# Second-chunk attention scores computed two heads at a time over three PSUM banks

A Trainium2 kernel in raw Bass, reviewed for correctness before it was run.

## The reference

~~~python
import math
import jax, jax.numpy as jnp
from jax import lax
import numpy as np
D_MODEL = 1024
BATCH = 1
SEQ = 256
DEPTH = 2
N_MIXERS = 2
N_SSM_LAYERS = (DEPTH + 1) // 2
N_ATTN_LAYERS = DEPTH // 2
RMS_EPS = 1e-6
SSM_GROUP = 16
SSM_GROUPS = D_MODEL // SSM_GROUP
SSM_STATE = 64
STEP_MIN = 1e-3
STEP_MAX = 1e-1
ATTN_HEAD_DIM = 64
ATTN_HEADS = D_MODEL // ATTN_HEAD_DIM
DILATED_GROUPS = ((128, 1), (512, 4), (2048, 16))
N_DIL_GROUPS = len(DILATED_GROUPS)
QKV_COLS = N_DIL_GROUPS * 3 * ATTN_HEADS * ATTN_HEAD_DIM
ATTN_BLOCK = 128
ROPE_THETA = 10000.0
PEER_HEADS = 8
PEER_N_KEYS = 128
PEER_N_EXPERTS = PEER_N_KEYS * PEER_N_KEYS
PEER_KEY_DIM = 256
PEER_HALF = PEER_KEY_DIM // 2
PEER_TOPK = 16
PEER_CHUNK = 128
kernel_name = "hybrid_s5_dilated_attn_peer"
def rms_norm(x, g):
    xf = x.astype(jnp.float32)
    y = xf * lax.rsqrt(jnp.mean(xf * xf, axis=-1, keepdims=True) + RMS_EPS)
    return (y * g.astype(jnp.float32)).astype(x.dtype)
def _complex_affine_combine(left, right):
    a1r, a1i, b1r, b1i = left
    a2r, a2i, b2r, b2i = right
    ar = a2r * a1r - a2i * a1i
    ai = a2r * a1i + a2i * a1r
    br = a2r * b1r - a2i * b1i + b2r
    bi = a2r * b1i + a2i * b1r + b2i
    return (ar, ai, br, bi)
def s5_mixer(h, lam_re, lam_im, log_step, b_re, b_im, c_re, c_im, d_skip, w_glu):
    f32 = jnp.float32
    bsz, seq, _ = h.shape
    u = h.astype(f32).reshape(bsz, seq, SSM_GROUPS, SSM_GROUP)
    lam_re = lam_re.astype(f32)
    lam_im = lam_im.astype(f32)
    step = jnp.exp(log_step.astype(f32))[:, None]
    mag = jnp.exp(lam_re * step)
    lb_re = mag * jnp.cos(lam_im * step)
    lb_im = mag * jnp.sin(lam_im * step)
    den = lam_re * lam_re + lam_im * lam_im
    num_re = lb_re - 1.0
    coef_re = (num_re * lam_re + lb_im * lam_im) / den
    coef_im = (lb_im * lam_re - num_re * lam_im) / den
    b_re = b_re.astype(f32)
    b_im = b_im.astype(f32)
    bb_re = coef_re[..., None] * b_re - coef_im[..., None] * b_im
    bb_im = coef_re[..., None] * b_im + coef_im[..., None] * b_re
    bu_re = jnp.einsum('blgh,gph->lbgp', u, bb_re)
    bu_im = jnp.einsum('blgh,gph->lbgp', u, bb_im)
    a_re = jnp.broadcast_to(lb_re, (seq, 1, SSM_GROUPS, SSM_STATE))
    a_im = jnp.broadcast_to(lb_im, (seq, 1, SSM_GROUPS, SSM_STATE))
    _, _, s_re, s_im = lax.associative_scan(_complex_affine_combine,
                                            (a_re, a_im, bu_re, bu_im), axis=0)
    y = (jnp.einsum('lbgp,ghp->blgh', s_re, c_re.astype(f32))
         - jnp.einsum('lbgp,ghp->blgh', s_im, c_im.astype(f32)))
    y = y.reshape(bsz, seq, D_MODEL) + d_skip.astype(f32) * h.astype(f32)
    y = jax.nn.gelu(y).astype(h.dtype)
    z = y @ w_glu
    val, gate = jnp.split(z, 2, axis=-1)
    return val * jax.nn.sigmoid(gate)
def rope(x, positions):
    dh = x.shape[-1]
    half = dh // 2
    inv = ROPE_THETA ** (-jnp.arange(half, dtype=jnp.float32) / half)
    ang = positions.astype(jnp.float32)[:, None] * inv[None, :]
    cos = jnp.cos(ang)[None, :, None, :]
    sin = jnp.sin(ang)[None, :, None, :]
    xf = x.astype(jnp.float32)
    x1, x2 = xf[..., :half], xf[..., half:]
    return jnp.concatenate([x1 * cos - x2 * sin, x2 * cos + x1 * sin], axis=-1).astype(x.dtype)
def dilated_window_attention(q, k, v, dilation, window):
    bsz, seq, nh, dh = q.shape
    m_len = seq // dilation
    c = min(ATTN_BLOCK, m_len)
    nblk = m_len // c
    steps = window // dilation
    def to_residues(t):
        return t.reshape(bsz, m_len, dilation, nh, dh).transpose(0, 2, 1, 3, 4)
    def band(t):
        tp = jnp.pad(t, ((0, 0), (0, 0), (c, 0), (0, 0), (0, 0)))
        tb = tp.reshape(bsz, dilation, nblk + 1, c, nh, dh)
        return jnp.concatenate([tb[:, :, :-1], tb[:, :, 1:]], axis=3)
    qb = to_residues(q).reshape(bsz, dilation, nblk, c, nh, dh)
    kb = band(to_residues(k))
    vb = band(to_residues(v))
    s = jnp.einsum('bdnqhe,bdnkhe->bdnhqk', qb, kb).astype(jnp.float32) * (dh ** -0.5)
    qi = jnp.arange(c)[:, None]
    ki = jnp.arange(2 * c)[None, :]
    dist = qi + c - ki
    blk = jnp.arange(nblk)[:, None, None]
    valid = (dist >= 0) & (dist <= steps) & (blk * c + ki - c >= 0)
    s = jnp.where(valid[:, None], s, -1e30)
    smax = jnp.max(s, axis=-1, keepdims=True)
    e = jnp.exp(s - smax)
    den = jnp.sum(e, axis=-1, keepdims=True)
    p = (e / den).astype(v.dtype)
    lse = smax[..., 0] + jnp.log(den[..., 0])
    o = jnp.einsum('bdnhqk,bdnkhe->bdnqhe', p, vb)
    o = o.transpose(0, 2, 3, 1, 4, 5).reshape(bsz, seq, nh, dh)
    lse = lse.transpose(0, 2, 4, 1, 3).reshape(bsz, seq, nh)
    return o, lse
def dilated_attention_mixer(h, w_qkv, w_o):
    bsz, seq, _ = h.shape
    qkv = (h @ w_qkv).reshape(bsz, seq, N_DIL_GROUPS, 3, ATTN_HEADS, ATTN_HEAD_DIM)
    pos = jnp.arange(seq)
    outs, lses = [], []
    for g, (window, dilation) in enumerate(DILATED_GROUPS):
        q = rope(qkv[:, :, g, 0], pos)
        k = rope(qkv[:, :, g, 1], pos)
        v = qkv[:, :, g, 2]
        o, lse = dilated_window_attention(q, k, v, dilation, window)
        outs.append(o)
        lses.append(lse)
    wts = jax.nn.softmax(jnp.stack(lses, axis=0), axis=0).astype(h.dtype)
    o = jnp.einsum('gblh,gblhe->blhe', wts, jnp.stack(outs, axis=0))
    return o.reshape(bsz, seq, ATTN_HEADS * ATTN_HEAD_DIM) @ w_o
def peer_ffn(h, w_q, sub_keys, u_tab, v_tab):
    bsz, seq, d = h.shape
    q = (h @ w_q).reshape(bsz, seq, PEER_HEADS, 2, PEER_HALF)
    s = jnp.einsum('blhpe,hpne->blhpn', q, sub_keys).astype(jnp.float32)
    s_top, i_top = lax.top_k(s, PEER_TOPK)
    cand = (s_top[..., 0, :, None] + s_top[..., 1, None, :]).reshape(bsz, seq, PEER_HEADS, -1)
    cand_idx = (i_top[..., 0, :, None] * PEER_N_KEYS + i_top[..., 1, None, :]).reshape(
        bsz, seq, PEER_HEADS, -1)
    best, pos = lax.top_k(cand, PEER_TOPK)
    idx = jnp.take_along_axis(cand_idx, pos, axis=-1)
    gate = jax.nn.softmax(best, axis=-1).astype(h.dtype)
    ntok = bsz * seq
    nchunk = ntok // PEER_CHUNK
    kk = PEER_HEADS * PEER_TOPK
    h_c = h.reshape(nchunk, PEER_CHUNK, d)
    i_c = idx.reshape(nchunk, PEER_CHUNK, kk)
    g_c = gate.reshape(nchunk, PEER_CHUNK, kk)
    def chunk_fn(args):
        hc, ic, gc = args
        act = jnp.einsum('cd,ckd->ck', hc, u_tab[ic])
        return jnp.einsum('ck,ckd->cd', gc * jax.nn.gelu(act), v_tab[ic])
    out = lax.map(chunk_fn, (h_c, i_c, g_c))
    return out.reshape(bsz, seq, d)
def setup_inputs(seed: int = 0) -> dict:
    key = jax.random.key(seed)
    ks = jax.random.split(key, 20)
    f32 = jnp.float32
    nrm = jax.random.normal
    nA, nB = N_SSM_LAYERS, N_ATTN_LAYERS
    G, P, H = SSM_GROUPS, SSM_STATE, SSM_GROUP
    x = nrm(ks[0], (BATCH, SEQ, D_MODEL), f32)
    norm_mix = 1.0 + 0.02 * nrm(ks[1], (DEPTH, D_MODEL), f32)
    norm_ffn = 1.0 + 0.02 * nrm(ks[2], (DEPTH, D_MODEL), f32)
    norm_final = 1.0 + 0.02 * nrm(ks[3], (D_MODEL,), f32)
    s5_lam_re = -0.5 + 0.01 * nrm(ks[4], (nA, G, P), f32)
    s5_lam_im = jnp.pi * jnp.arange(P, dtype=f32) + 0.01 * nrm(ks[5], (nA, G, P), f32)
    s5_log_step = jax.random.uniform(ks[6], (nA, G), f32,
                                     minval=math.log(STEP_MIN), maxval=math.log(STEP_MAX))
    s5_b_re = nrm(ks[7], (nA, G, P, H), f32) * (2 * H) ** -0.5
    s5_b_im = nrm(ks[8], (nA, G, P, H), f32) * (2 * H) ** -0.5
    s5_c_re = nrm(ks[9], (nA, G, H, P), f32) * (2 * P) ** -0.5
    s5_c_im = nrm(ks[10], (nA, G, H, P), f32) * (2 * P) ** -0.5
    s5_d = nrm(ks[11], (nA, D_MODEL), f32)
    s5_w_glu = nrm(ks[12], (nA, D_MODEL, 2 * D_MODEL), f32) * D_MODEL ** -0.5
    attn_w_qkv = nrm(ks[13], (nB, D_MODEL, QKV_COLS), f32) * D_MODEL ** -0.5
    attn_w_o = nrm(ks[14], (nB, ATTN_HEADS * ATTN_HEAD_DIM, D_MODEL), f32) * (
        ATTN_HEADS * ATTN_HEAD_DIM) ** -0.5
    peer_w_q = nrm(ks[15], (DEPTH, D_MODEL, PEER_HEADS * PEER_KEY_DIM), f32) * D_MODEL ** -0.5
    peer_sub_keys = nrm(ks[16], (DEPTH, PEER_HEADS, 2, PEER_N_KEYS, PEER_HALF), f32) * PEER_HALF ** -0.5
    peer_u = nrm(ks[17], (DEPTH, PEER_N_EXPERTS, D_MODEL), f32) * D_MODEL ** -0.5
    peer_v = nrm(ks[18], (DEPTH, PEER_N_EXPERTS, D_MODEL), f32) * PEER_HEADS ** -0.5
    return {"x": x, "norm_mix": norm_mix, "norm_ffn": norm_ffn, "norm_final": norm_final,
            "s5_lam_re": s5_lam_re, "s5_lam_im": s5_lam_im, "s5_log_step": s5_log_step,
            "s5_b_re": s5_b_re, "s5_b_im": s5_b_im, "s5_c_re": s5_c_re, "s5_c_im": s5_c_im,
            "s5_d": s5_d, "s5_w_glu": s5_w_glu, "attn_w_qkv": attn_w_qkv, "attn_w_o": attn_w_o,
            "peer_w_q": peer_w_q, "peer_sub_keys": peer_sub_keys, "peer_u": peer_u,
            "peer_v": peer_v}
def reference(x, norm_mix, norm_ffn, norm_final, s5_lam_re, s5_lam_im, s5_log_step,
              s5_b_re, s5_b_im, s5_c_re, s5_c_im, s5_d, s5_w_glu, attn_w_qkv, attn_w_o,
              peer_w_q, peer_sub_keys, peer_u, peer_v):
    for i in range(DEPTH):
        h = rms_norm(x, norm_mix[i])
        j = i // N_MIXERS
        if i % N_MIXERS == 0:
            mix = s5_mixer(h, s5_lam_re[j], s5_lam_im[j], s5_log_step[j], s5_b_re[j],
                           s5_b_im[j], s5_c_re[j], s5_c_im[j], s5_d[j], s5_w_glu[j])
        else:
            mix = dilated_attention_mixer(h, attn_w_qkv[j], attn_w_o[j])
        x = x + mix
        h = rms_norm(x, norm_ffn[i])
        x = x + peer_ffn(h, peer_w_q[i], peer_sub_keys[i], peer_u[i], peer_v[i])
    return rms_norm(x, norm_final)
_drawn_inputs = setup_inputs
def setup_inputs(seed=0):
    import zlib
    import numpy as np
    out = dict(_drawn_inputs(seed))
    spreads = {}
    factors = {}
    for name, (base, spread) in spreads.items():
        noise = np.random.default_rng([zlib.crc32(name.encode()), seed]).standard_normal(out[name].shape)
        drawn = base * np.exp(spread * noise) if base else spread * noise
        out[name] = __import__('jax').numpy.asarray(drawn.astype(out[name].dtype))
    for name, factor in factors.items():
        out[name] = (out[name] * factor).astype(out[name].dtype)
    return out
~~~

## The kernel before

This version passed the check below.

Parts that the change does not touch are left out, as marked.

~~~python
from collections import namedtuple
from contextlib import ExitStack
import numpy as np
import concourse.bass as bass
from concourse import mybir
F32 = mybir.dt.float32
U32 = mybir.dt.uint32
ALU = mybir.AluOpType
ACT = mybir.ActivationFunctionType
AX = mybir.AxisListType
P = 128
D = 1024
SEQ = 256
NC = SEQ // P
KT = D // P
EPS = 1e-6
GROUPS, STATE, GH = 64, 64, 16
PAIRS = GROUPS // 2
PPT = PAIRS // KT
HEADS, DH = 16, 64
DILATED = ((128, 1), (512, 4), (2048, 16))
NG = len(DILATED)
PH, NKEYS, TOPK = 8, 128, 16
QUARTERS = 4
QH, QHP = PH // QUARTERS, 2 * PH // QUARTERS
QSTEPS = QH * TOPK
HP = 2 * PH
STEPS = PH * TOPK
RING = 8
PAIRS_G = STEPS // 2
QUAD = 4
TG = P // QUAD
QUADS = STEPS // QUAD
QPQ = QUADS // QUARTERS
BLOCK = 512
NH = HEADS // 2
NEG = -3.0e38
MASKED = -8.0e30
TWO_PI = 6.283185
HALF_PI = 1.5707963
ROUND = 12582912.0
# ... lines 42 to 44 left out
C_ID, C_RAMP, C_IOTA, C_COS, C_SIN, C_REP, C_ALL = 0, 128, 256, 272, 400, 528, 656
M_AT = (0, NG * P)
M_ALL = NG * P + NG * 2 * P
A_WORDS = 15872
# ... lines 49 to 55 left out
def build(nc, x, gains, lam, b_in, c_out, d_skip, w_glu, w_qkv, w_o, w_q, keys, experts, consts,
          masks, out):
    ctx = ExitStack()
    with ctx:
        def sb(name, shape, dt=F32):
            return ctx.enter_context(nc.sbuf_tensor(name, shape, dt))
        def sem(name):
            return ctx.enter_context(nc.semaphore(name))
        X = sb("X", [P, NC, D])
        H = sb("H", [P, D])
# ... lines 66 to 79 left out
        S = sb("S", [P, 2, 2, TG])
# ... lines 81 to 90 left out
        ps = ctx.enter_context(nc.psum_tensor("ps", [P, 8, 512], F32))
# ... lines 92 to 95 left out
        own = con[:, C_REP:C_REP + TG]
        def banks(a, b):
            return ps[:, a:b, :].rearrange("p b n -> p (b n)")
        def view(t, at, *shape):
# ... lines 100 to 110 left out
        WB = view(area, 8192, KT, 2, P)
        CW = view(area, 10240, PAIRS, 2, 32)
# ... lines 113 to 116 left out
        MG = [view(area, 12288 + 512 * i, PPT, P) for i in (4, 5)]
        ZR, ZI = [view(hflat, 512 * i, PPT, P) for i in range(2)]
# ... lines 119 to 130 left out
        def top_k_places(small, big):
            best, pos, posi, posj = [view(small, 192 + 32 * i, QH, TOPK) for i in range(4)]
            return TopK(stop=view(small, 0, QHP, TOPK), itop=view(small, 64, QHP, TOPK).bitcast(U32),
                        itopf=view(small, 128, QHP, TOPK), best=best, pos=pos.bitcast(U32),
                        posi=posi.bitcast(U32), posj=posj.bitcast(U32),
# ... lines 136 to 144 left out
        def top_k_at(ph, i):
            return late_places if ph == 0 and i >= 2 else places
        MS = view(qs, 0, PPT, P)
        K0 = view(area, 0, NG, 8, P)
        V0 = view(area, 3072, NG, D)
        K1 = view(area, 6144, NG, 4, P)
        V1 = view(area, 7680, NG, BLOCK)
        QT = view(area, 9216, NG, 4, P)
        RA = view(area, 10752, BLOCK)
        RB = view(area, 11264, BLOCK)
        RR = [view(area, 11776 + BLOCK * i, BLOCK) for i in range(2)]
        SS = [view(area, 10752 + 768 * i, 768) for i in range(2)]
        PT = [view(area, 12288 + 768 * i, 768) for i in range(2)]
        mask = view(area, 13824, 2 * NG * P)
        O = view(area, 14592, D)
        ring = view(ringmem, 0, RING, 2 * D)
        Hodd = view(area, 6144, 2, D)
        def hrep(phase, j):
            return Hodd[:, j, :] if phase % 2 and j < 2 else Hrep[:, j, :]
        x_in = [sem(f"x_in{c}") for c in range(NC)]
        con_in = sem("con_in")
# ... lines 166 to 202 left out
        zi_ready = sem("zi_ready")
        z0_ready = sem("z0_ready")
        pool_prod = sem("pool_prod")
        ms_ready = sem("ms_ready")
        scanned = sem("scanned")
        cw_ready = sem("cw_ready")
        bu_ready = sem("bu_ready")
        bu_used = sem("bu_used")
        prod_ready = sem("prod_ready")
        y_ready = sem("y_ready")
        y_open = sem("y_open")
        y_base = sem("y_base")
        y_gelu = sem("y_gelu")
        sig_ready = sem("sig_ready")
        glu_done = sem("glu_done")
        q_copied = sem("q_copied")
        first_q = sem("first_q")
        score_done = sem("score_done")
        score_copied = sem("score_copied")
        best_ready = sem("best_ready")
        gate_exp = sem("gate_exp")
        sel_ready = sem("sel_ready")
        idx_ready = sem("idx_ready")
        first_rows = sem("first_rows")
        h_spread = sem("h_spread")
        hrep_ready = sem("hrep_ready")
        landed = [sem(f"landed{i}") for i in range(RING)]
        dots_ready = sem("dots_ready")
        gelu_ready = sem("gelu_ready")
        gated = sem("gated")
        s_ready = sem("s_ready")
        v_pe = sem("v_pe")
        peer_done = sem("peer_done")
        acc_roped = sem("acc_roped")
        acc_v = sem("acc_v")
        roped = sem("roped")
        qk_turned = sem("qk_turned")
        qk_copied = sem("qk_copied")
        s_done = sem("s_done")
        s_masked = sem("s_masked")
        nmx_ready = sem("nmx_ready")
        p_ready = sem("p_ready")
        p_turned = sem("p_turned")
        pT_copied = sem("pT_copied")
        pv_done = sem("pv_done")
        o_scaled = sem("o_scaled")
        o_turned = sem("o_turned")
        oT_ready = sem("oT_ready")
        wo_done = sem("wo_done")
        out_ready = sem("out_ready")
        out_done = sem("out_done")
        block = ctx.enter_context(nc.Block())
        class Gather:
            def __init__(self, slot):
                self.slot, self.done = slot, 0
            def at(self, phase, n):
                if phase is None:
                    return
                end = STEPS * phase + 2 * min(n, PAIRS_G)
                while self.done < end:
                    self.slot(self.done)
                    self.done += 1
        def event(ph, i, heads=(0, QH)):
            if ph == 0 and i == 0:
                return heads[1]
            last_phase = ph == 2 * NC - 1 and (i > 0 or heads[1] > 1)
            return QUARTERS * ph + i + 2 + last_phase
        FIRST = [(0, 0, (h, h + 1)) for h in range(QH)]
        LAST = [(2 * NC - 1, 0, (h, h + 1)) for h in range(QH)]
        BANKS0 = (5, 6, 7, 4)
        PARTS0_AT = (4, 5, 6, 7, 9, 13, 17, 21, 25, 27, 30, 34)
        S5_AT = 10, 14, 19, 23, 28, 32, 37, 41, 46
        ON_POOL = {5: 1, 6: 1}
        ACT_TURNS = 3
        SPREAD_TO = (2, 3, 2, 3, 2, 3, 4, 2)
        SPREAD_BEHIND = (None, None, 0, 1, 2, 3, None, 4)
        TOPK_PARTS = 4
        GLU_AT, NORM1_AT, WQ_AT = 46, 51, 54
        QKV_AT = 3, 27
        PARTS_AT = (1, 3, 4, 5, 7, 8, 9, 10, 11, 13, 14, 15)
        HEADS_AT = 17
        HALF_AT = 21
        WO_AT = 49
        HEAD_PARTS = (58, 58, 59, 59), (60, 60, 61, 61)
        HEAD_GATE = 59, 61
        LATE_AT = None, (1, 2, 4), (6, 8, 10), (14, 16, 18)
        LAST_PARTS = (None, None, None, None, 5, 7, 9, 11, 14, 17, 20, 23, 25, 28, 31, 34)
        LAST_NORM = 40
        @block.sync
        def _(sp):
            def load_gain(n):
                which = n % 2
                sp.dma_start(gains_at[which][:, :],
                             gains[n:n + 1, :].to_broadcast([P, D])).then_inc(gain_in[which], 16)
            def load_keys(layer):
                sp.dma_start(keysT[:, :, :], keys[layer]).then_inc(keys_in, 16)
            sp.dma_start(small[:, 0:3, :], lam).then_inc(lam_in, 16)
            sp.dma_start(con[:, 0:C_IOTA], consts[:, 0:C_IOTA]).then_inc(ramp_in, 16)
            sp.dma_start(X[:, 0, :], x[0:P, :]).then_inc(x_in[0], 16)
            load_gain(0)
            sp.dma_start(WB.rearrange("p a b c -> p (a b c)"), b_in).then_inc(wb_in, 16)
            sp.dma_start(craw[:, :, :, :], c_out).then_inc(craw_in, 16)
            sp.dma_start(con[:, C_IOTA:C_ALL], consts[:, C_IOTA:C_ALL]).then_inc(con_in, 16)
            sp.dma_start(skip[:, :], d_skip).then_inc(skip_in, 16)
            sp.dma_start(X[:, 1, :], x[P:2 * P, :]).then_inc(x_in[1], 16)
            def weights(layer, c, first, last):
                for i in range(first, last):
                    n = item(layer, c, i)
                    if layer == 0:
                        src = w_glu[i] if i < WQ0 else w_q[0, i - WQ0]
                    elif i < WO:
                        src = w_qkv[i]
                    elif i < WQ1:
                        src = w_o[i - WO]
                    else:
                        src = w_q[1, i - WQ1]
                    if n == 1:
                        sp.wait_ge(glu_used, 2)
                    if n >= 2:
                        sp.wait_ge(w_used, n - 1)
                    sp.dma_start(wt[:, n % 2].rearrange("p k n -> p (k n)"), src).then_inc(w_in[n % 2], 16)
            def next_gain(e, n):
                sp.wait_ge(normed, e + 1)
# ... lines 326 to 340 left out
            for c in range(NC):
                weights(1, c, 0, 8)
                sp.wait_ge(score_done, event(1 + c, QUARTERS - 1))
                if c == 0:
                    load_keys(1)
                n = NG * P * (c + 1)
                sp.dma_start(mask[:, 0:n], masks[:, M_AT[c]:M_AT[c] + n]).then_inc(mask_in, 16)
                weights(1, c, 8, ITEMS1)
            next_gain(norm_event(1, 1, 0), 4)
# ... lines 350 to 354 left out
        def _(pe):
            def slot(s):
                u, second = divmod(s, 2)
                if not second:
                    return
                phase, at = divmod(s, STEPS)
                n, j = divmod(at, QUAD)
                pe.wait_ge(s_ready, u + 1)
                if n == 0 and phase:
                    pe.wait_ge(peer_done, phase)
                for half in range(2):
                    for i in range(2):
                        t = j - 1 + i
                        last = pe.matmul(ps[TG * t:TG * (t + 1), half, :], S[:, u % 2, i, :],
                                         ring[:, (2 * u + i) % RING, D + half * 512:D + (half + 1) * 512],
                                         start=(n == 0), stop=(n == QUADS - 1), skip_group_check=True)
                last.then_inc(v_pe, 1)
            g = Gather(slot)
            def spread_block(phase, u, bank, behind):
                j, half = divmod(u, 2)
                rows_j = slice(TG * j, TG * (j + 1))
                if behind is not None:
                    pe.wait_ge(hrep_ready, 2 * QUAD * phase + behind + 1)
                pe.matmul(ps[:, bank, :], rep[rows_j, :], H[rows_j, half * 512:(half + 1) * 512],
                          start=True, stop=True, skip_group_check=True).then_inc(h_spread, 1)
            def spread_first():
                pe.wait_ge(normed, norm_event(0, 0, 1) + 1)
                for u in range(2 * QUAD):
                    spread_block(0, u, u % 4, u - 4 if u >= 4 else None)
            def spread_next(phase, blocks):
                for u in blocks:
# ... lines 386 to 498 left out
            def s5_y(c, k):
                u = KT * c + k
                pe.wait_ge(prod_ready, u + 1)
                if c == 0 and k in ON_POOL:
                    pe.wait_ge(pool_prod, k - min(ON_POOL) + 1)
                if k == 0 and c == 0:
                    pe.wait_ge(cw_ready, 4)
                pe.wait_ge(y_base, u + 1)
                p1, p2, p3, p4 = (Q1, Q2, Q3, Q4) if c == 0 else (P1, P2, P3, P4)
                for i, (w, m) in enumerate(((0, p1), (0, p3), (1, p2), (1, p4))):
                    for q in range(PPT):
                        last = pe.matmul(ps[32 * q:32 * (q + 1), 2, 0:P],
                                         CW[:, PPT * k + q, w, :], m[:, q, :],
                                         start=False, stop=(i == 3),
                                         skip_group_check=True)
                last.then_inc(y_ready, 1)
            def glu_first(k):
                pe.wait_ge(y_gelu, k + 1)
                for i in (2, 0, 3, 1):
                    if k == 0:
                        pe.wait_ge(glu_in[i], 16)
                    if i == 1:
                        if k + 1 < KT:
                            pe.wait_ge(y_base, k + 2)
                        last = pe.matmul(ps[:, 2, P:512], gT[:, k, :], wglu[1][:, k, 0:384], start=False,
                                         stop=(k == KT - 1), skip_group_check=True)
                        if k == KT - 1:
                            last = glu_rest(k)
                    else:
                        bank = (3, None, 0, 1)[i]
                        last = pe.matmul(ps[:, bank, :], gT[:, k, :], wglu[i][:, k, :], start=(k == 0),
                                         stop=(k == KT - 1), skip_group_check=True)
                    if k == KT - 1:
                        last.then_inc(glu_used, 1)
            def glu_rest(k):
                return pe.matmul(ps[:, 4, 0:P], gT[:, k, :], wglu[1][:, k, 384:512], start=(k == 0),
                                 stop=(k == KT - 1), skip_group_check=True)
            def first_scores():
                e = norm_event(0, 0, 1)
                turn_halves(H, e, 1)
                pe.wait_ge(half_copied, 2)
                def score(count, bank, i, parts=(0, 1, 2, 3)):
                    pe.wait_ge(q_copied, count)
                    for m in parts:
                        last = pe.matmul(ps[:, bank, m * P:(m + 1) * P], qT[:, i % 2, m, :],
                                         keysT[:, QHP * i + m, :], start=True, stop=True,
                                         skip_group_check=True)
                    last.then_inc(score_done, 1)
                project_turned(item(0, 0, WQ0), 4, e, parts=(0, 1), done=first_q)
# ... lines 548 to 564 left out
            def layer0(gphase, c):
                e = norm_event(0, c, 0)
                if c == 0:
                    turn_halves(H, e, 0)
                    pe.wait_ge(half_copied, 1)
                    pe.wait_ge(wb_in, 16)
                else:
                    turn(H, e)
                    g.at(gphase, S5_AT[0])
                    pe.wait_ge(hT_ready, e + 1)
                    pe.wait_ge(best_ready, event(0, 1))
                    pe.wait_ge(score_copied, 1)
                s5_bu(c, 0)
                open_y()
                for k in range(KT):
                    g.at(gphase, S5_AT[k] + (1 if k else 2))
                    if k + 1 < KT:
                        s5_bu(c, k + 1)
                    g.at(gphase, S5_AT[k] + (2 if k else 3))
                    if c == 0 and k == KT - 1:
                        pe.wait_ge(bu_used, KT)
                        for n in range(k - 1):
                            glu_rest(n)
                    if c == 0 and k:
                        glu_first(k - 1)
                    if c == 0 and k == KT - 1:
                        glu_rest(k - 1)
                    s5_y(c, k)
                if c == 0:
                    glu_first(KT - 1)
                    first_scores()
                    return
                for i in range(4):
                    g.at(gphase, GLU_AT + i)
                    if i == 0:
                        pe.wait_ge(y_gelu, KT * (c + 1))
                    project(item(0, c, GLU + i), 4 + i, gT)
                peer_scores(gphase, 0, c, NORM1_AT, WQ_AT)
            def attn_turn(n):
                m = 2 * (n // 3) + n % 3
                pe.wait_ge(roped, m + 1)
                if m >= 2:
                    pe.wait_ge(qk_copied, m - 1)
                for j in range(4):
                    last = pe.transpose(ps[:, 4 + m % 2, j * P:(j + 1) * P],
                                        RR[m % 2][:, j * P:(j + 1) * P], ident)
                last.then_inc(qk_turned, 1)
            def attn_s(c, half, h):
                u = HEADS * c + NH * half + h
                rows = slice(DH * (h % 2), DH * (h % 2 + 1))
                if h >= 2 - c:
                    pe.wait_ge(s_masked, u - 1 + c)
                for gr in range(NG):
                    for kb in range(c + 1):
                        at = (1 - c) * 512 * (u % 2) + (gr * (c + 1) + kb) * P
                        kt = K0[rows, gr, 4 * half + h // 2, :] if kb == 0 else K1[rows, gr, h // 2, :]
                        last = pe.matmul(ps[:, 2 + at // 512, at % 512:at % 512 + P],
                                         QT[rows, gr, h // 2, :], kt, start=True, stop=True,
                                         skip_group_check=True)
                last.then_inc(s_done, 1)
            def attn_pt(c, half, h):
                u = HEADS * c + NH * half + h
                pe.wait_ge(p_ready, u + 1)
                if u:
                    pe.wait_ge(pT_copied, u)
                for j in range(NG * (c + 1)):
                    last = pe.transpose(ps[:, 5 + j // 4, (j % 4) * P:(j % 4 + 1) * P],
                                        SS[u % 2][:, j * P:(j + 1) * P], ident)
                last.then_inc(p_turned, 1)
            def attn_pv(c, half, h):
                u = HEADS * c + NH * half + h
                pe.wait_ge(pT_copied, u + 1)
                if h == 0 and u:
                    pe.wait_ge(o_scaled, 2 * c + half)
                n = NG * (c + 1)
                for j in range(n):
                    gr, kb = divmod(j, c + 1)
                    vv = (V0[:, gr, (NH * half + h) * DH:(NH * half + h + 1) * DH] if kb == 0 else
                          V1[:, gr, h * DH:(h + 1) * DH])
                    last = pe.matmul(ps[:, 7, h * DH:(h + 1) * DH], PT[u % 2][:, j * P:(j + 1) * P], vv,
                                     start=(j == 0), stop=(j == n - 1), skip_group_check=True)
                last.then_inc(pv_done, 1)
            def layer1(gphase, c):
                e = norm_event(1, c, 0)
                g.at(gphase, 1)
                pe.wait_ge(hrep_ready, 2 * QUAD * (gphase + 1))
                turn(H, e)
                for half in range(2):
                    base = QKV_AT[half]
                    for j in range(11):
                        g.at(gphase, base + j)
                        n = 9 * (2 * c + half) + j
                        if j < 9:
                            if j == 0 and half == 0:
                                pe.wait_ge(hT_ready, e + 1)
                            if j == 0 and half == 1:
                                pe.wait_ge(s_masked, HEADS * c + NH)
                            if j >= 2 and j % 3 == 1:
                                pe.wait_ge(acc_v, (n - 2) // 3 + 1)
                            elif j >= 2:
                                pe.wait_ge(acc_roped, 2 * ((n - 2) // 3) + (n - 2) % 3 + 1)
                            project(item(1, c, QKV + 9 * half + j), 2 + j % 2, hT)
                        if j == 2 and half == 0:
                            pe.wait_ge(best_ready, event(c + 1, 1))
                        if j >= 2 and (j - 2) % 3 < 2:
                            attn_turn(n - 2)
                    base = HEADS_AT + HALF_AT * half
                    for i in range(NH + 3):
                        g.at(gphase, base + i)
                        if i == 0:
# ... lines 675 to 677 left out
                            pe.wait_ge(acc_v, 3 * (2 * c + half + 1))
                        if 2 <= i < NH + 2:
                            attn_pt(c, half, i - 2)
                        if i >= 3:
                            attn_pv(c, half, i - 3)
                        if i < NH:
                            attn_s(c, half, i)
                g.at(gphase, WO_AT)
# ... lines 686 to 707 left out
        def _(act):
# ... lines 709 to 713 left out
            def slot(s):
                u, second = divmod(s, 2)
                if not second:
                    return
                phase, at = divmod(s, STEPS)
                n, j = divmod(at, QUAD)
                if at % QSTEPS == 1:
                    act.wait_ge(idx_ready, event(phase, at // QSTEPS, (0, 1)))
                if phase in (0, 2 * NC - 1) and at == QSTEPS // QH + 1:
                    act.wait_ge(idx_ready, event(phase, 0))
                if u >= 2:
# ... lines 725 to 758 left out
            def copy_turn(dst, src_ready, count, done):
                act.wait_ge(src_ready, count)
                act.copy(dst[:, :, :].rearrange("p k t -> p (k t)"), banks(2, 4)).then_inc(done, 1)
            def copy_half(half, event, use):
                if half == 0:
# ... lines 764 to 886 left out
            def first_layer0():
# ... lines 888 to 919 left out
                root(norm_event(0, 1, 0))
                def copy_q(i, bank, parts=slice(0, QHP)):
                    act.copy(qT[:, i % 2, parts].rearrange("p k t -> p (k t)"),
                             ps[:, bank, P * parts.start:P * parts.stop]).then_inc(q_copied, 1)
# ... lines 924 to 948 left out
            def layer0(gphase, c):
# ... lines 950 to 966 left out
                act.wait_ge(w_used, item(0, c, GLU + 4))
                act.activation(sig, banks(6, 8), ACT.Sigmoid).then_inc(sig_ready, 1)
                peer_scores(gphase, 0, c, NORM1_AT, WQ_AT)
            def exp_p(c, half, h):
                u, n = HEADS * c + NH * half + h, NG * P * (c + 1)
                act.wait_ge(nmx_ready, u + 1)
                act.activation(SS[u % 2][:, 0:n], SS[u % 2][:, 0:n], ACT.Exp, bias=nmx[:, u:u + 1],
                               scale=DH ** -0.5, accum_out=den[:, u:u + 1]).then_inc(p_ready, 1)
            def copy_pt(c, half, h):
                u, n = HEADS * c + NH * half + h, NG * P * (c + 1)
                act.wait_ge(p_turned, u + 1)
                if u >= 2:
                    act.wait_ge(pv_done, u - 1)
                act.copy(PT[u % 2][:, 0:n], banks(5, 7)[:, 0:n]).then_inc(pT_copied, 1)
            def layer1(gphase, c):
                e = norm_event(1, c, 0)
# ... lines 983 to 1016 left out
            act.wait_ge(lam_in, 16)
            act.activation(step, small[:, 2, :], ACT.Exp).then_inc(lam_act, 1)
            act.wait_ge(lam_dve, 1)
            act.activation(mag, xr, ACT.Exp).then_inc(lam_act, 1)
# ... lines 1021 to 1122 left out
        def _(v):
# ... lines 1124 to 1147 left out
            def peer_end(phase):
# ... lines 1149 to 1152 left out
                v.wait_ge(v_pe, PAIRS_G * (phase + 1))
                v.tensor_tensor(X[:, c, :], X[:, c, :], banks(0, 2), ALU.add).then_inc(peer_done, 1)
            def norm_sum(c):
                link(v.tensor_tensor_reduce(gflat, X[:, c, :], X[:, c, :], 1.0, 0.0, ALU.mult,
# ... lines 1157 to 1185 left out
            def s5_lambda():
                v.wait_ge(lam_in, 16)
                v.wait_ge(lam_act, 1)
                v.tensor_tensor(xr, lre, step, ALU.mult).then_inc(lam_dve, 1)
                link(v.tensor_tensor(turn, lim, step, ALU.mult))
                link(v.tensor_scalar(turn, turn, 1.0 / (2.0 * np.pi), None, ALU.mult))
# ... lines 1192 to 1349 left out
            def best_of_halves(ph, i, heads):
                w = top_k_at(ph, i)
                if ph == 0 and i >= 2:
                    sc = late_scores[i - 2]
                    v.wait_ge(score_copied, 1)
                else:
                    bank = 4 + i + (heads == (1, 2)) if ph else 4 if heads == (0, 1) else BANKS0[i]
                    sc = ps[:, bank, :].rearrange("p (a n) -> p a n", a=QHP)
                if ph == 0 and i == 0:
                    v.wait_ge(con_in, 16)
                v.wait_ge(score_done, event(ph, i, heads) if ph or i == 0 else event(0, QUARTERS - 1))
                halves = range(2 * heads[0], 2 * heads[1])
                for m in halves:
# ... lines 1363 to 1368 left out
            def sum_pairs(ph, i, heads):
# ... lines 1370 to 1376 left out
                link(last)
                hs = slice(*heads)
                ms = slice(2 * heads[0], 2 * heads[1])
                pairs = w.stop.rearrange("p (h two) k -> p h two k", two=2)
                v.tensor_copy(w.itopf[:, ms], w.itop[:, ms])
# ... lines 1382 to 1385 left out
            def best_of_sums(ph, i, heads):
                w = top_k_at(ph, i)
                cand2 = w.S2.rearrange("p (h two) n -> p h (two n)", two=2)
                hs = slice(*heads)
                for h in range(*heads):
                    last = v.max(w.best[:, h, 0:8], w.cand[:, h, :])
# ... lines 1392 to 1405 left out
            def find_experts(ph, i, heads):
                w = top_k_at(ph, i)
                e, nh = event(ph, i, heads), heads[1] - heads[0]
                ihalves = w.itopf.rearrange("p (h two) k -> p h two k", two=2)
                hs, steps = slice(*heads), slice(TOPK * heads[0], TOPK * heads[1])
                v.tensor_scalar(w.posi[:, hs], w.pos[:, hs], 4, None, ALU.logical_shift_right)
                link(v.tensor_scalar(w.posj[:, hs], w.pos[:, hs], TOPK - 1, None, ALU.bitwise_and))
# ... lines 1413 to 1424 left out
                link(v.tensor_reduce(w.found[:, :, steps], eq, AX.X, ALU.add))
                if e > 1:
                    v.wait_ge(idx_ready, e - 1)
                v.scalar_tensor_tensor(out=sel[:, 0, steps], in0=w.found[:, 0, steps], scalar=float(NKEYS),
                                       in1=w.found[:, 1, steps], op0=ALU.mult, op1=ALU.add)
                v.wait_ge(gate_exp, e)
                link(v.tensor_reduce(w.gsum[:, hs], w.gex[:, hs], AX.X, ALU.add))
                link(v.reciprocal(w.grec[:, hs], w.gsum[:, hs]))
                v.tensor_tensor(sel[:, 1, steps].rearrange("p (h k) -> p h k", h=nh), w.gex[:, hs],
                                spread(w.grec[:, hs], 2, [P, nh, TOPK]), ALU.mult).then_inc(sel_ready, 1)
            def other_quarters(ph):
                for i in range(1, QUARTERS):
                    for part in range(TOPK_PARTS):
                        g.at(ph, LAST_PARTS[TOPK_PARTS * i + part])
                        top_k_part(ph, i, part)
            def rope(c, half, j):
                n = 9 * (2 * c + half) + j
                m = 2 * (n // 3) + n % 3
                v.wait_ge(w_used, item(1, c, QKV + 9 * half + j) + 1)
                shape = [P, NH, DH]
                acc, ra, rb, rr = [t.rearrange("p (h e) -> p h e", h=NH)
                                   for t in (ps[:, 2 + j % 2, :], RA, RB, RR[m % 2])]
                cos = con[:, C_COS + DH * c:C_COS + DH * (c + 1)]
                sin = con[:, C_SIN + DH * c:C_SIN + DH * (c + 1)]
                if m:
                    v.wait_ge(roped, m)
                v.tensor_tensor(ra, acc, spread(cos, 1, shape), ALU.mult)
                v.tensor_tensor(rb, acc, spread(sin, 1, shape), ALU.mult).then_inc(acc_roped, 1)
                v.wait_ge(acc_roped, m + 1)
                if m >= 2:
                    v.wait_ge(qk_turned, m - 1)
                lo, hi = slice(0, DH // 2), slice(DH // 2, DH)
                v.tensor_tensor(rr[:, :, lo], ra[:, :, lo], rb[:, :, hi], ALU.subtract)
                v.tensor_tensor(rr[:, :, hi], ra[:, :, hi], rb[:, :, lo], ALU.add).then_inc(roped, 1)
            def attn_mask(c, half, h):
                u, n = HEADS * c + NH * half + h, NG * P * (c + 1)
                v.wait_ge(s_done, u + 1)
                if u >= 2:
                    v.wait_ge(p_turned, u - 1)
                at = (1 - c) * 512 * (u % 2)
                v.tensor_tensor_reduce(SS[u % 2][:, 0:n], banks(2, 4)[:, at:at + n], mask[:, 0:n],
                                       1.0, NEG, ALU.add, ALU.max, mx[:, u:u + 1]).then_inc(s_masked, 1)
                v.wait_ge(s_masked, u + 1)
                v.tensor_scalar(nmx[:, u:u + 1], mx[:, u:u + 1], -(DH ** -0.5), None,
                                ALU.mult).then_inc(nmx_ready, 1)
            def attn_scale(c, half):
                u = HEADS * c + NH * half
                v.wait_ge(pv_done, u + NH)
                v.wait_ge(p_ready, u + NH)
                link(v.reciprocal(rden[:, u:u + NH], den[:, u:u + NH]))
                v.tensor_tensor(O[:, half * BLOCK:(half + 1) * BLOCK].rearrange("p (h e) -> p h e", h=NH),
                                ps[:, 7, :].rearrange("p (h e) -> p h e", h=NH),
                                spread(rden[:, u:u + NH], 2, [P, NH, DH]), ALU.mult).then_inc(o_scaled, 1)
            def layer1(gphase, c):
                norm(gphase, 0, c, norm_event(1, c, 0), normed, h_spread, 2 * QUAD * (2 + c))
                for half in range(2):
                    base = QKV_AT[half]
                    for n in range(1 if half == 0 else base + 1, (PARTS_AT[-1] + 1, base + 11)[half]):
                        g.at(gphase, n)
                        if half == 0 and n in PARTS_AT:
                            i, part = divmod(PARTS_AT.index(n), TOPK_PARTS)
                            top_k_part(gphase, i + 1, part)
                        j = n - base - 2
                        if 0 <= j < 9 and j % 3 < 2:
                            rope(c, half, j)
                    base = HEADS_AT + HALF_AT * half
                    if half == 0:
                        v.wait_ge(mask_in, 16 * (c + 1))
                    for i in range(1, NH + 1):
                        g.at(gphase, base + i)
                        attn_mask(c, half, i - 1)
                    g.at(gphase, base + (NH + 2) + 1)
                    attn_scale(c, half)
                g.at(gphase, WO_AT + 3)
                v.wait_ge(w_used, item(1, c, WO + 2))
                v.tensor_tensor(X[:, c, :], X[:, c, :], banks(4, 6), ALU.add).then_inc(wo_done, 1)
                v.wait_ge(wo_done, c + 1)
                norm(gphase, WO_AT + 3, c, norm_event(1, c, 1), normed, None, 0)
                if c == 0:
                    top_k(gphase, WO_AT + 9, 2 + c, 0)
                    return
                for h in range(QH):
                    for part in range(TOPK_PARTS):
# ... lines 1508 to 1530 left out
def _constants():
# ... lines 1532 to 1535 left out
    con[:, C_REP:C_REP + P] = np.tile(np.eye(TG), (QUAD, QUAD))
    inv = np.float32(10000.0) ** (-np.arange(DH // 2, dtype=np.float32) / np.float32(DH // 2))
    ang = np.arange(SEQ, dtype=np.float32)[:, None] * inv.astype(np.float32)[None, :]
    for c in range(NC):
        a = np.tile(ang[c * P:(c + 1) * P], (1, 2))
        con[:, C_COS + DH * c:C_COS + DH * (c + 1)] = np.cos(a)
        con[:, C_SIN + DH * c:C_SIN + DH * (c + 1)] = np.sin(a)
    masks = np.zeros((P, M_ALL), np.float32)
    for c in range(NC):
        n = P * (c + 1)
        for g, (window, dilation) in enumerate(DILATED):
            dist = (c * P + np.arange(P))[:, None] - np.arange(n)[None, :]
            seen = (dist >= 0) & (dist <= window) & (dist % dilation == 0)
            masks[:, M_AT[c] + g * n:M_AT[c] + (g + 1) * n] = np.where(seen, 0.0, MASKED)
    return con, masks
def _layout(i):
    con, masks = _constants()
    def by_state(t):
        return t.reshape(PAIRS, 2, STATE).transpose(1, 2, 0).reshape(P, PAIRS)
    step = np.repeat(i["s5_log_step"][0], STATE).reshape(GROUPS, STATE)
    lam = np.stack([by_state(i["s5_lam_re"][0]), by_state(i["s5_lam_im"][0]), by_state(step)], 1)
    b = np.stack([i["s5_b_re"][0], i["s5_b_im"][0]])
    b = b.reshape(2, KT, 8, STATE, GH).transpose(2, 4, 1, 0, 3)
# ... lines 1559 to 1562 left out
    def by_item(w):
        n = w.shape[1] // BLOCK
        return w.reshape(KT, P, n, BLOCK).transpose(2, 1, 0, 3).reshape(n, P, KT * BLOCK)
    qkv = by_item(i["attn_w_qkv"][0]).reshape(9, 2, P, KT * BLOCK)
    c = np.stack([i["s5_c_re"][0], i["s5_c_im"][0]])
    c = c.reshape(2, PAIRS, 2, GH, STATE).transpose(2, 4, 0, 1, 3).reshape(P, 2, PAIRS, GH)
    return {
        "x": i["x"].reshape(SEQ, D),
        "gains": np.stack([i["norm_mix"][0], i["norm_ffn"][0], i["norm_mix"][1], i["norm_ffn"][1],
# ... lines 1572 to 1582 left out
def kernel(**inputs):
# ... lines 1584 to 1588 left out
    ap = {k: nc.dram_tensor(k, a.shape, mybir.dt.from_np(a.dtype), kind="ExternalInput").ap()
          for k, a in arrays.items()}
    out = nc.dram_tensor("out", (SEQ, D), F32, kind="ExternalOutput").ap()
# ... lines 1592 to 1596 left out
~~~

## The change

For the second chunk of tokens, the score matmuls of an even and an odd head are issued as one interleaved group. The two heads sit on partitions 0-63 and 64-127, so their matmuls can overlap in the PE array. Each head gets its own 768-column region, so a pair spans PSUM banks 2 to 4, and `SCORE_ORDER` interleaves the heads so that neighbouring matmuls of different heads land in different banks. A new semaphore, `bank_3_left`, keeps the second head out of the shared bank 3 until the first head's blocks there are finished.

~~~diff
--- before.py
+++ after.py
@@ -238,8 +238,9 @@
         roped = sem("roped")
         qk_turned = sem("qk_turned")
         qk_copied = sem("qk_copied")
         s_done = sem("s_done")
+        bank_3_left = sem("bank_3_left")
         s_masked = sem("s_masked")
         nmx_ready = sem("nmx_ready")
         p_ready = sem("p_ready")
         p_turned = sem("p_turned")
@@ -261,8 +262,10 @@
                 end = STEPS * phase + 2 * min(n, PAIRS_G)
                 while self.done < end:
                     self.slot(self.done)
                     self.done += 1
+        def score_at(c, h):
+            return (768 if c else 512) * (h % 2)
         def event(ph, i, heads=(0, QH)):
             if ph == 0 and i == 0:
                 return heads[1]
             last_phase = ph == 2 * NC - 1 and (i > 0 or heads[1] > 1)
@@ -282,8 +285,11 @@
         PARTS_AT = (1, 3, 4, 5, 7, 8, 9, 10, 11, 13, 14, 15)
         HEADS_AT = 17
         HALF_AT = 21
         WO_AT = 49
+        HEADS_BY_TWO = (1,)
+        SCORE_ORDER = ([(i, j) for j in range(NG) for i in range(2)],
+                       [(0, 4), (1, 2), (0, 5), (1, 3), (1, 0), (0, 0), (1, 1), (0, 1), (0, 2), (1, 4), (0, 3), (1, 5)])
         HEAD_PARTS = (58, 58, 59, 59), (60, 60, 61, 61)
         HEAD_GATE = 59, 61
         LATE_AT = None, (1, 2, 4), (6, 8, 10), (14, 16, 18)
         LAST_PARTS = (None, None, None, None, 5, 7, 9, 11, 14, 17, 20, 23, 25, 28, 31, 34)
@@ -608,16 +614,36 @@
                 for j in range(4):
                     last = pe.transpose(ps[:, 4 + m % 2, j * P:(j + 1) * P],
                                         RR[m % 2][:, j * P:(j + 1) * P], ident)
                 last.then_inc(qk_turned, 1)
+            def attn_s_two(c, half, h):
+                u = HEADS * c + NH * half + h
+                if h:
+                    pe.wait_ge(s_masked, u)
+                for step, (second, j) in enumerate(SCORE_ORDER[c]):
+                    if c == 1 and step == 4:
+                        pe.wait_ge(bank_3_left, (NH * half + h) // 2 + 1)
+                    gr, kb = divmod(j, c + 1)
+                    rows = slice(DH * second, DH * (second + 1))
+                    at = score_at(c, h + second) + j * P
+                    kt = K0[rows, gr, 4 * half + h // 2, :] if kb == 0 else K1[rows, gr, h // 2, :]
+                    last = pe.matmul(ps[:, 2 + at // 512, at % 512:at % 512 + P],
+                                     QT[rows, gr, h // 2, :], kt, start=True, stop=True,
+                                     skip_group_check=True)
+                    if step >= 0:
+                        last.then_inc(s_done, 1)
             def attn_s(c, half, h):
+                if c in HEADS_BY_TWO:
+                    if h % 2 == 0:
+                        attn_s_two(c, half, h)
+                    return
                 u = HEADS * c + NH * half + h
                 rows = slice(DH * (h % 2), DH * (h % 2 + 1))
                 if h >= 2 - c:
                     pe.wait_ge(s_masked, u - 1 + c)
                 for gr in range(NG):
                     for kb in range(c + 1):
-                        at = (1 - c) * 512 * (u % 2) + (gr * (c + 1) + kb) * P
+                        at = score_at(c, h) + (gr * (c + 1) + kb) * P
                         kt = K0[rows, gr, 4 * half + h // 2, :] if kb == 0 else K1[rows, gr, h // 2, :]
                         last = pe.matmul(ps[:, 2 + at // 512, at % 512:at % 512 + P],
                                          QT[rows, gr, h // 2, :], kt, start=True, stop=True,
                                          skip_group_check=True)
@@ -1460,10 +1486,10 @@
                 u, n = HEADS * c + NH * half + h, NG * P * (c + 1)
                 v.wait_ge(s_done, u + 1)
                 if u >= 2:
                     v.wait_ge(p_turned, u - 1)
-                at = (1 - c) * 512 * (u % 2)
-                v.tensor_tensor_reduce(SS[u % 2][:, 0:n], banks(2, 4)[:, at:at + n], mask[:, 0:n],
+                at = score_at(c, h)
+                v.tensor_tensor_reduce(SS[u % 2][:, 0:n], banks(2, 5)[:, at:at + n], mask[:, 0:n],
                                        1.0, NEG, ALU.add, ALU.max, mx[:, u:u + 1]).then_inc(s_masked, 1)
                 v.wait_ge(s_masked, u + 1)
                 v.tensor_scalar(nmx[:, u:u + 1], mx[:, u:u + 1], -(DH ** -0.5), None,
                                 ALU.mult).then_inc(nmx_ready, 1)
~~~

## The check

The check is the build for the chip, then a run in the instruction-level simulator with its race detector on. The run must end, and the outputs must be finite and agree with the reference within bounds. The ways it can end:

A. it passes
B. a data race: two accesses to the same memory (SBUF, PSUM or DRAM) that nothing orders, a PSUM bank conflict among them
C. a semaphore race: a wait that different increments can meet, or an increment or clear that is not ordered with a wait and can change what the wait sees
D. deadlock or hang: instructions wait on each other for ever, whether the build finds the cycle, the simulator stops, or the run times out
E. NaN or inf turns up in an output or on the way
F. wrong values: finite, but they differ from the reference by more than the check allows
G. a read of memory that was never written or still holds another tile's data, or an access out of bounds
H. the build refuses the kernel: no space, an operand or instruction that the hardware rules do not allow, or a check of the builder such as low-precision accumulation
I. the chip stops the program with an error

## The review, before the run

**c = 0.** `HEADS_BY_TWO = (1,)` keeps the old path. `score_at(0, h)` is `512 * (h % 2)`, equal to the old `512 * (u % 2)` because `HEADS * c + NH * half` is even. `s_done` still rises by one per head and stands at 16 after the chunk. Safe.

**Addresses, c = 1.** Head 0 takes columns 0-767 of `banks(2, 5)` and head 1 takes 768-1535. Every block is 128 wide and aligned, so none crosses a bank. `SCORE_ORDER[1]` names each of the 12 (head, j) pairs once. The widened `banks(2, 5)` view covers `at + n = 1536`. Safe.

**Bank 4.** It is now a score bank. `attn_turn` used it earlier, and its copies must finish before QT can be read. The exact wait is in the omitted lines, but the old code needed that order too. `attn_pt` uses banks 5-6 and `attn_pv` uses bank 7, so neither overlaps. Before half 1 projects, PE waits for `s_masked >= HEADS * c + NH`. Probably safe.

**Reuse between pairs.** `pe.wait_ge(s_masked, u)` for h = 2, 4, 6 means both heads of the previous pair have been read. Sound, provided the masks read at the right time.

**`s_done`: the least trustworthy place.** The consumer is unchanged: `v.wait_ge(s_done, u + 1)`, which assumes one increment per head, given once that head is complete. The producer now runs `if step >= 0: last.then_inc(s_done, 1)`. That condition is always true, so a pair gives 12 increments instead of two. The increments that fit the wait would be on steps 10 and 11, the last block of each head.

Work it out for the first pair of c = 1, where u = 16:
- Step 0, (0, 4), writes column 512, the start of bank 3, and `s_done` becomes 17.
- Step 1, (1, 2), writes column 1024 in bank 4, giving 18.
- Step 2, (0, 5), writes columns 640-767 in bank 3, giving 19.
- Step 3, (1, 3), writes column 1152 in bank 4, giving 20.

VectorE needs 17, which step 0 alone supplies. Its other wait, `p_turned >= 15`, was met by the 16 heads of chunk 0. It then reads columns 0-767. Step 2 writes 640-767 inside that range and signals only at 19, so nothing orders the write against the read. This is an unordered PE write and VectorE read in bank 3. The Trainium skill's PSUM page describes such an overlap on one bank and quadrant as a collision. The read also takes old contents for blocks 0-3, which PE has not yet issued. The next mask, u = 17, needs 18 and has the same problem with step 3 in bank 4.

**`bank_3_left`.** PE executes `pe.wait_ge(bank_3_left, (NH * half + h) // 2 + 1)` at step 4, so the first pair needs 1. The semaphore is created by this change and no line increments it. Step 2's matmul, the last of head 0 in bank 3, is the natural place. PE therefore stops for ever at step 4 of the first pair.

**Which comes first.** Steps 0-3 issue before the stuck wait. The visible gather bookkeeping does not appear to hold VectorE back. PE has passed position 17, VectorE needs position 18, and row 35 reuses the ring slot of row 27, which is already consumed. VectorE should therefore reach the premature read while PE is parked. The race is met at that read, whereas the hang shows only when every engine has run dry. If the detector credits a late wait with every increment seen so far, the hang would be reported instead.

**Numerics, dtypes.** Operands and scales are unchanged. The stale scores are finite old accumulators, so NaN is unlikely before the stop.

Chances: A 1%, B 59%, C 3%, D 33%, E 0%, F 2%, G 1%, H 1%, I 0%.
Forecast: B

## The result

The version failed with a data race.

~~~text
PsumBankConflict: PSUM bank conflict (core 0): DVE READ(ps) and the earlier PE WRITE(ps) both use PSUM bank 3, partitions 0-31, and nothing orders them: the earlier instruction is PE instruction #2009 and engine DVE is only synchronized with PE instructions through #2007. Two engines may not access one 2048-byte PSUM bank within the same 32-partition quadrant at the same time, reads included and whether or not their bytes overlap (here partitions 0-127 on PE and 0-127 on DVE): the bank is one single-ported RAM per partition and the hardware does not arbitrate. On trn2 the NEFF runs to completion and NRT reports TRAINIUM_NC_ERROR_TYPE_PSUM_COLLISION (NRT_EXEC_COMPLETED_WITH_ERR, code 1004), a colliding read can return corrupted data and a colliding Activation or DVE write is mostly dropped; measured for every pairing of a PE write, an Activation read or write and a DVE read or write in one block, clean across quadrants and across banks. Order the two with a semaphore wait, or put them on different banks. (neuron-cc's scheduler fences such pairs, in a pass concourse does not run; Tile serializes the accesses to each PSUM bank.)
Prior Instruction I-2669 :  PE Matmult out=[dt.float32@ps_set+1664:[[4096, 128], [1, 128]]] in=[dt.float32@area_set+7168:[[15872, 64], [1, 128]], dt.float32@area_set+10240:[[15872, 64], [1, 128]]] start_tensor_calc=True stop_tensor_calc=True tile_size=(64, 128) tile_position=(0, 0)  update:S[s_done]++1
Current Instruction I-11644 : DVE TENSOR_TENSOR_REDUCE_ADD_MAX wait:S[p_turned]>=15 out=[dt.float32@area_set+10752:[[15872, 128], [1, 768]], dt.float32@mx_set+16:[[32, 128], [1, 1]]] in=[dt.float32@ps_set+1024:[[4096, 128], [1, 768]], dt.float32@area_set+13824:[[15872, 128], [1, 768]], -300000000000000000000000000000000000000, 1] isa_opcode=174 verify=True op_name=TENSOR_TENSOR_REDUCE_ADD_MAX rd1_en=True subdim=0 shape=CustomDveShape.TTSS imm2=0.0 row=2 perf_max=0 stateful=False 
~~~

## The repair

A later version passed the same check. Against the failing version:

~~~diff
--- before.py
+++ after.py
@@ -623,19 +623,21 @@
                     if c == 1 and step == 4:
                         pe.wait_ge(bank_3_left, (NH * half + h) // 2 + 1)
                     gr, kb = divmod(j, c + 1)
                     rows = slice(DH * second, DH * (second + 1))
                     at = score_at(c, h + second) + j * P
                     kt = K0[rows, gr, 4 * half + h // 2, :] if kb == 0 else K1[rows, gr, h // 2, :]
                     last = pe.matmul(ps[:, 2 + at // 512, at % 512:at % 512 + P],
                                      QT[rows, gr, h // 2, :], kt, start=True, stop=True,
                                      skip_group_check=True)
-                    if step >= 0:
+                    if c == 1 and step == 2:
+                        last.then_inc(bank_3_left, 1)
+                    if step >= len(SCORE_ORDER[c]) - 2:
                         last.then_inc(s_done, 1)
             def attn_s(c, half, h):
                 if c in HEADS_BY_TWO:
                     if h % 2 == 0:
                         attn_s_two(c, half, h)
                     return
                 u = HEADS * c + NH * half + h
                 rows = slice(DH * (h % 2), DH * (h % 2 + 1))
                 if h >= 2 - c:
~~~

## Why

**The fault.** In `attn_s_two` the line `if step >= 0:` guards `last.then_inc(s_done, 1)`. It is true on every trip, so a pair of heads run to its end would raise `s_done` twelve times. The consumer in `attn_mask` still counts one increment per finished head: `v.wait_ge(s_done, u + 1)`.

**Which instructions collide.** The VectorE instruction writes `mx_set+16` and waits for `p_turned` at 15, which is `u - 1`. So u = 16, the first head of chunk 1. It reads 768 columns from `ps_set+1024`, which is columns 0-767 of `banks(2, 5)`, in banks 2 and 3.

The PE instruction writes `ps_set+1664`, which is column 640. Its operands are `area_set+7168` (K1, gr = 2) and `area_set+10240` (QT, gr = 2, first pair) on 64 partitions. That is block j = 5 of head 0, step 2 of `SCORE_ORDER[1]`. Its printed `update:S[s_done]++1` shows the unconditional increment.

**The order of events.** Chunk 0 leaves `s_done` at 16. Step 0 raises it to 17, step 1 to 18 and step 2 to 19. The wait for u = 16 needs 17, so step 0 alone meets it.

The message says VectorE is synchronized through PE #2007 and the colliding write is #2009. With one PE matmul per step and nothing between them, these are step 0 and step 2. Step 2's write to columns 640-767 of bank 3 is therefore not ordered with a read that covers those columns.

**A second defect behind it.** At step 4 PE executes `pe.wait_ge(bank_3_left, (NH * half + h) // 2 + 1)`. The change creates that semaphore and no line of it adds an increment. Unchanged lines cannot name it. In code order the waiter is step 4, and its natural signaller would be the earlier step 2. PE would stand there for ever. The run ended on the race, so the hang itself was not shown.

This also makes the early read wrong in content. Head 0's blocks 0-3 are steps 5, 7, 8 and 10, all beyond that wait, so columns 0-511 could not have been written by then.

**The repair.** `if step >= len(SCORE_ORDER[c]) - 2:` removes the reported race. It leaves increments on steps 10 and 11 only.
- Step 10 is (0, 3), the last block of head 0, and gives 17. The other head's blocks in bank 3 are steps 4 and 6, already past.
- Step 11 is (1, 5), column 1408 in bank 4, which head 0's read does not touch. It gives 18 and completes head 1.

So every wait again means a finished head. This is a cure and not a silencing of the check.

`if c == 1 and step == 2:` with `last.then_inc(bank_3_left, 1)` does not remove the reported race. It supplies the missing signal: one per pair, 1 to 8 over both halves, matching the waits. The step is right because steps 0 and 2 are head 0's only blocks in bank 3 and step 4 is head 1's first. The PSUM page explains why the wait is there: TensorE writes from different row tiles may not hit one bank and quadrant together.

By the arithmetic, the `s_done` condition alone would leave a hang. Neither part of the repair was run separately.

**Not settled.** Whether PE was already parked at step 4 when VectorE read, and how the detector credits a wait that is met late, are not shown.

## On a chip

Yes: the PSUM page of the Trainium skill reports that a TensorE write overlapping a VectorE read in one bank and quadrant raises `PSUM_COLLISION` and mostly returns wrong data, though whether step 2 really overlaps the read depends on timing. By the code, the read also takes old contents for columns 0-511, and PE then never passes the `bank_3_left` wait, so the program would not finish; neither was run on a chip.

## The review in hindsight

The review was right in cause, place and letter. The deciding step was to run the always-true condition against the unchanged consumer with real numbers: 16 after chunk 0, 17 after step 0, a wait for 17, and a step 2 write to "640-767 inside that range". The message names that very column, bank 3 and u = 16.

It also placed the increments where the repair put them, steps 10 and 11 for `s_done` and step 2 for `bank_3_left`. It then separated the two defects by asking which is met first: VectorE can reach its read while PE is parked, and, it held, a hang shows only once nothing can move. One doubt it left open, how the detector credits a late wait, is not resolved by the message.

There is a small incompleteness. For u = 17 it named only step 3 in bank 4. That head reads columns 768-1535, so step 2's write in bank 3 would conflict as well, because the wait for 18 is met by step 1. The forecast does not depend on this.

## What to carry to other kernels

When a producer is rewritten to interleave several units of work, recount its increments against the unchanged wait, and name the exact instruction whose increment meets it. Check that the group's last write to every bank the consumer reads, not merely to the bytes, is that instruction or an earlier one, and that the next group's writes wait for the read. For each semaphore a change creates, find both the wait and the increment, and when two defects are present ask which one execution meets first.
